# A change to a kernel

A Trainium2 kernel in Tile. Each change is traced through the code before it is run; then its result is given, and at the end why.

## The inputs

From the reference program:

~~~python
D_MODEL = 1024
BATCH = 1
SEQ = 1024
DEPTH = 1
HYENA_WIDTH = D_MODEL // 2
ATTN_WIDTH = D_MODEL - HYENA_WIDTH
ATTN_HEAD_DIM = 64
ATTN_HEADS = ATTN_WIDTH // (2 * ATTN_HEAD_DIM)
IN_WIDTH = 3 * HYENA_WIDTH + 3 * ATTN_WIDTH
FILTER_EMB_DIM = 33
FILTER_ORDER = 64
FILTER_TARGET = 1e-2
FILTER_FAST_DECAY_PCT = 0.3
FILTER_SLOW_DECAY_PCT = 1.5
D_FF = 4 * D_MODEL
ROPE_THETA = 10000.0
Q_BLOCK = 128
NORM_EPS = 1e-6
SUBLN_EPS = 1e-5
kernel_name = 'hybrid_hyena_diffattn_encoder_block'
F32 = jnp.float32
_first_inputs = setup_inputs
_narrow_inputs = setup_inputs
~~~

The reference program's inputs, by name, type and shape:

~~~text
x: float32 [1, 1024, 1024]
attn_pre_gain: float32 [1, 1024]
attn_post_gain: float32 [1, 1024]
w_in: float32 [1, 1024, 3072]
conv_w: float32 [1, 3, 1536]
conv_b: float32 [1, 1536]
filt_w1: float32 [1, 33, 64]
filt_b1: float32 [1, 64]
filt_w2: float32 [1, 64, 64]
filt_b2: float32 [1, 64]
filt_w3: float32 [1, 64, 64]
filt_b3: float32 [1, 64]
filt_w4: float32 [1, 64, 1024]
filt_freq: float32 [1, 64]
filt_bias: float32 [1, 512]
lam_q1: float32 [1, 64]
lam_k1: float32 [1, 64]
lam_q2: float32 [1, 64]
lam_k2: float32 [1, 64]
subln_gain: float32 [1, 128]
w_out: float32 [1, 1024, 1024]
mlp_pre_gain: float32 [1, 1024]
mlp_post_gain: float32 [1, 1024]
w_up: float32 [1, 1024, 4096]
w_down: float32 [1, 4096, 1024]
~~~

## The kernel

This version passes the check below. Parts that the changes do not touch are left out, as marked.

~~~python
import math
from contextlib import ExitStack
import concourse.bass as bass
import concourse.tile as tile
from concourse import mybir
from concourse.masks import make_identity
from concourse._compat import with_exitstack
F32 = mybir.dt.float32
F32R = mybir.dt.float32r
I32 = mybir.dt.int32
AF = mybir.ActivationFunctionType
ALU = mybir.AluOpType
AX = mybir.AxisListType
PSUM = bass.MemoryType.PSUM
P = 128
D = 1024
L = 1024
KT = D // P
HW = 512
NH = 4
DH = 64
NF = 32
EPS = 1e-6
SUB_EPS = 1e-5
DEPTH = 1
MIX0 = (0,)
MIX = (1, 2)
HP = 100
ORDER = (4, 8, "mlp", 5, 9, "s0", 6, 10, "s1", 7, 11)
LAG = 2
STK = 2
SPLIT = 0
VSTEP = {i: (2 * i, 2 * i + 1) for i in range(4)}
PSTEP = (6, 8, 10, 12, 14, 16, 18, 20)
LAG2 = 4
LAM_INIT = 0.8 - 0.6 * math.exp(0.0)
MAGIC = 12582912.0
PI_LO = 3.1415925
# ... lines 39 to 42 left out
def encoder_block(ctx, tc, a, out):
    nc = tc.nc
    mm = nc.tensor.matmul
    act = nc.scalar.activation
    V = nc.vector
    G = nc.gpsimd
    cp = ctx.enter_context(tc.tile_pool(name="cp", bufs=1))
    sm = ctx.enter_context(tc.tile_pool(name="sm", bufs=4))
    S = ctx.enter_context(tc.tile_pool(name="S", bufs=1))
    psum = {}
    def psum_phase(n, **bufs):
        if "ctx" in psum:
            psum["ctx"].__exit__(None, None, None)
        psum["ctx"] = tc.tile_pool(name=f"ps{n}", bufs=1, space=PSUM, reuse_waits="tile")
        psum["pool"] = psum["ctx"].__enter__()
        psum["bufs"] = bufs
    psum_phase(0, b2=2, b1=4)
    NBUF = {"A": 32, "B": 12, "W": 6, "T": 8, "U": 6}
    def slot(tag, shape, dt, name):
        return S.tile(shape, dt, tag=tag, bufs=NBUF[tag], name=name)
    def bank(name, tag="b1"):
        return psum["pool"].tile([P, 512], F32, tag=tag, bufs=psum["bufs"][tag], name=name)
    def bank2(name):
        return psum["pool"].tile([P, 1024], F32, tag="b2", bufs=psum["bufs"]["b2"], name=name)
    def f32(t):
        return t.bitcast(F32)
    def rsqrt(v, n, name):
        r = sm.tile([P, n], F32, tag="rs_r", name=name + "_r")
        h = sm.tile([P, n], F32, tag="rs_h", name=name + "_h")
        t = sm.tile([P, n], F32, tag="rs_t", name=name + "_t")
        V.tensor_scalar(out=r.bitcast(I32), in0=v.bitcast(I32), scalar1=-0.5, scalar2=1597463007.0,
                        op0=ALU.mult, op1=ALU.add)
        V.tensor_scalar(out=h, in0=v, scalar1=-0.5, scalar2=None, op0=ALU.mult)
        for _ in range(3):
            V.tensor_tensor(out=t, in0=r, in1=r, op=ALU.mult)
            V.tensor_tensor(out=t, in0=t, in1=h, op=ALU.mult)
            V.scalar_tensor_tensor(out=r, in0=t, scalar=1.5, in1=r, op0=ALU.add, op1=ALU.mult)
        return r
    def mean_rstd(ssq, n, name):
        v = sm.tile([P, n], F32, tag="rs_v", name=name + "_v")
        r = sm.tile([P, n], F32, tag="rs_r", name=name + "_r")
        t = sm.tile([P, n], F32, tag="rs_t", name=name + "_t")
        act(out=t, in_=ssq, func=AF.Sqrt, scale=1.0 / D, bias=eps_t)
        V.tensor_scalar(out=v, in0=ssq, scalar1=-0.5 / D, scalar2=-0.5 * EPS, op0=ALU.mult, op1=ALU.add)
        V.reciprocal(out=r, in_=t)
        if n == 1:
            V.scalar_tensor_tensor(out=t, in0=r, scalar=v, in1=r, op0=ALU.mult, op1=ALU.mult)
        else:
            V.tensor_tensor(out=t, in0=r, in1=r, op=ALU.mult)
            V.tensor_tensor(out=t, in0=t, in1=v, op=ALU.mult)
        V.scalar_tensor_tensor(out=r, in0=t, scalar=1.5, in1=r, op0=ALU.add, op1=ALU.mult)
        return r
    eps_t = cp.tile([P, 1], F32, name="eps_t")
    V.memset(eps_t, EPS)
    warm = cp.tile([P, 1], F32, name="warm")
    act(out=warm, in_=eps_t, func=AF.Sqrt)
    ident = cp.tile([P, P], F32, name="ident")
    make_identity(nc, ident)
    ones = cp.tile([P, 1], F32, name="ones")
    V.memset(ones, 1.0)
# ... lines 103 to 105 left out
    def load_x(i):
        xt = slot("T", [P, D], F32, f"x{i}")
        nc.sync.dma_start(out=xt, in_=xv[i // 2, i % 2])
        xs.append(xt)
    for i in range(4):
        load_x(i)
# ... lines 112 to 115 left out
    def load_rows():
        nc.sync.dma_start(out=rows[8:44], in_=a["conv_w"].rearrange("o w (k p) -> (o w k) p", p=P))
        nc.sync.dma_start(out=rows[44:56], in_=a["conv_b"].rearrange("o (k p) -> (o k) p", p=P))
        nc.sync.dma_start(out=rows[56:57], in_=a["subln_gain"])
        for n, nm in enumerate(("filt_b1", "filt_b2", "filt_b3", "filt_freq")):
            nc.sync.dma_start(out=rows[57 + n:58 + n].rearrange("o (g f) -> o g f", g=2),
                              in_=a[nm].rearrange("(o g) f -> o g f", g=1).broadcast_to([1, 2, 64]))
    cols = cp.tile([P, 64], F32, name="cols")
    sub8 = cp.tile([P, 1], F32, name="sub8")
    gcols = cp.tile([P, 8], F32, name="gcols")
    def load_cols(t, to):
        n = t.shape[0]
        colp = bank("colp")
        nc.tensor.transpose(out=colp[:, 0:n], in_=t, identity=ident[0:n, 0:n])
        V.tensor_copy(out=to, in_=colp[:, 0:n])
    def pre_gain(k):
        return gcols[:, k:k + 1]
    def conv_w(w, c):
        return cols[:, 8 + w * 12 + c:9 + w * 12 + c]
    def conv_b(c):
        return cols[:, 44 + c:45 + c]
    def col_raw(w, c, name, tag="W"):
        raw = slot(tag, [P, KT, P], F32, name + "_raw")
        nc.sync.dma_start(out=raw, in_=w.rearrange("(k p) n -> p k n", p=P)[:, :, c * P:(c + 1) * P])
        return raw
    def col_split(raw, name, tag="W"):
        return col_split_as(raw, name, tag, [P, KT, P])
    def col_split_as(raw, name, tag, shape):
        hi = slot(tag, shape, F32R, name + "_hi")
        act(out=hi, in_=raw, func=AF.Copy)
        lo = slot(tag, shape, F32R, name + "_lo")
        G.tensor_tensor(out=lo, in0=raw, in1=f32(hi), op=ALU.subtract)
        return hi, lo
    def col_weights(w, c, name, tag="W"):
        return col_split(col_raw(w, c, name, tag), name, tag)
    wcols = {}
    pj = {}
    def project_k(c, hf, k):
        if c not in pj:
            if c not in wcols:
                wcols[c] = col_weights(a["w_in"][0], c, f"wi{c}")
            pj[c] = bank2(f"pj{c}")
        hi, lo = wcols[c]
        for n, (w, s) in enumerate(((hi, 0), (hi, 1), (lo, 0))):
            mm(out=pj[c][:, hf * 512:hf * 512 + 512], lhsT=w[:, k, :], rhs=hT[k][s][hf],
               start=(k == 0 and n == 0), stop=(k == KT - 1 and n == 2))
    def project(c):
        if c not in pj:
            for hf in range(2):
                for k in range(KT):
                    project_k(c, hf, k)
        return pj[c]
    hT = [[[None, None] for _ in range(2)] for _ in range(KT)]
    ssq = cp.tile([P, 8], F32, name="ssq")
    xn = {}
    def square(i):
        xn[i] = slot("U" if i < 4 else "B", [P, D], F32, f"xn{i}")
        act(out=xn[i], in_=xs[i], func=AF.Square, accum_out=ssq[:, i:i + 1])
    def normalize(i0, n):
        r = mean_rstd(ssq[:, i0:i0 + n], n, f"n1_{i0}")
        for i in range(n):
            V.tensor_scalar(out=xn[i0 + i], in0=xs[i0 + i], scalar1=r[:, i:i + 1], scalar2=None, op0=ALU.mult)
    def norm_t(hf, k):
        tp = bank(f"n1t{hf}_{k}")
        for i in range(4):
            nc.tensor.transpose(out=tp[:, i * P:(i + 1) * P], in_=xn[4 * hf + i][:, k * P:(k + 1) * P], identity=ident)
        hi = slot("A", [P, 512], F32R, f"hT{k}_{hf}_0")
        lo = slot("A", [P, 512], F32R, f"hT{k}_{hf}_1")
        act(out=hi, in_=tp, func=AF.Identity, scale=pre_gain(k))
        V.scalar_tensor_tensor(out=lo, in0=tp, scalar=pre_gain(k), in1=f32(hi), op0=ALU.mult, op1=ALU.subtract)
        hT[k][0][hf], hT[k][1][hf] = hi, lo
    E = mybir.EngineType
    with tc.manual_schedule(engines={E.PE, E.Activation, E.DVE, E.Pool}):
# ... lines 189 to 199 left out
        wcols[4] = col_split(raws[4], "wi4")
# ... lines 201 to 227 left out
        wcols[9] = col_split(raws[9], "wi9", "B")
        for k in range(KT):
            project_k(8, 1, k)
    def short_conv(c, tag, name):
        pt = project(c)
        o = slot(tag, [P, L], F32, name)
        act(out=o, in_=pt, func=AF.Identity, scale=conv_w(1, c), bias=conv_b(c))
        for (w, od, id_, n) in ((0, 256, 0, 768), (0, 1, 768, 255), (2, 0, 256, 768), (2, 768, 1, 255)):
            V.scalar_tensor_tensor(out=o[:, od:od + n], in0=pt[:, id_:id_ + n], scalar=conv_w(w, c),
                                   in1=o[:, od:od + n], op0=ALU.mult, op1=ALU.add)
        return o
    g_dram = [[tc.dram_tile([P, 2, 512], F32, name=f"gd{u}_{m}") for m in range(2)] for u in range(4)]
    q_dram = [[tc.dram_tile([P, 2, 512], F32, name=f"pq{u}_{m}") for m in range(2)] for u in range(4)]
    fwd_cache = {}
    def load_fwd(kt, name):
        ts = []
        for j in range(4):
            t = slot("B", [P, 2, 2, 2, P], F32R, f"fw{name}{kt}_{j}")
            G.dma_start(out=t.rearrange("p a b c k -> p (a b c k)"), in_=a["c_fwd"][kt, j])
            ts.append(t)
        return ts
    def dft(pt, col, fw, cs, rhs):
        n = 0
        for rt in range(2):
            for (s, o) in ((0, 0), (0, 1), (1, 0)):
                mm(out=pt[:, col:col + 256], lhsT=fw[:, rt, cs, s, :], rhs=rhs(o, rt),
                   start=(n == 0), stop=(n == 5))
                n += 1
    def copy_bank(pt, name):
        t = slot("T", [P, 512], F32, name)
        nc.scalar.copy(out=t, in_=pt)
        return t
    def slots_of(b0, b2, b1, b3, o1, o3, name):
# ... lines 261 to 263 left out
        V.tensor_tensor(out=e[:, 0, :], in0=b0, in1=b2s, op=ALU.add)
        V.tensor_tensor(out=e[:, 1, :], in0=b0, in1=b2s, op=ALU.subtract)
        b3s = copy_bank(b3, f"b3{name}")
        V.tensor_tensor(out=o[:, 0, :], in0=b1, in1=b3s, op=ALU.add)
# ... lines 268 to 274 left out
        X = [slot("T", [P, 2, 512], F32, f"X{m}{name}") for m in range(2)]
# ... lines 276 to 279 left out
    def filter_mlp():
# ... lines 281 to 292 left out
        for n in range(3):
# ... lines 294 to 304 left out
            h = cp.tile([P, 512], F32, tag="gb2", name=f"h{n}") if n == 2 else slot("B", [P, 512], F32, f"h{n}")
            act(out=h, in_=ag, func=AF.Sin)
        h3 = h
        w4sd = cp.tile([P, 2, HW], F32, tag="gb1", name="w4sd")
        V.tensor_tensor(out=w4sd[:, 0, :], in0=w4[:, 0, :], in1=w4[:, 1, :], op=ALU.add)
        V.tensor_tensor(out=w4sd[:, 1, :], in0=w4[:, 0, :], in1=w4[:, 1, :], op=ALU.subtract)
        return h3, w4sd
    def filter_spectrum(hf):
# ... lines 313 to 334 left out
        for kt in range(2):
            fw = load_fwd(kt, f"g{hf}")
            def pair(j, cs, name):
                pt = bank(name)
                dft(pt, 0, fw[j], cs, lambda o, rt: hsd[j][o][:, rt, 0, :])
                dft(pt, 256, fw[j], 1 - cs, lambda o, rt: hsd[j][o][:, rt, 1, :])
                return pt
# ... lines 342 to 348 left out
            X = slots_of(b0, b2, b1, b3, o1, o3, nm)
            for m in range(2):
                nc.sync.dma_start(out=g_dram[2 * kt + hf][m], in_=X[m])
    def conv_unit(kt, hf, fw, uv):
        u = 2 * kt + hf
        c0 = hf * 256
        nm = f"u{hf}{kt}"
# ... lines 356 to 361 left out
        X = slots_of(bs[0], bs[2], bs[1], bs[3], None, None, nm)
        Y = []
# ... lines 364 to 379 left out
        V.tensor_tensor(out=ab[:, 0, :], in0=y0, in1=y1, op=ALU.add)
        V.tensor_tensor(out=ab[:, 1, :], in0=y2, in1=y3, op=ALU.add)
        V.tensor_tensor(out=df[:, 0, :], in0=y0, in1=y1, op=ALU.subtract)
        V.tensor_tensor(out=df[:, 1, 0:256], in0=y3[:, 256:512], in1=y2[:, 256:512], op=ALU.subtract)
        V.tensor_tensor(out=df[:, 1, 256:512], in0=y2[:, 0:256], in1=y3[:, 0:256], op=ALU.subtract)
# ... lines 385 to 417 left out
    def rotary(t, hd):
        pt = project(12 + 4 * t + hd)
        nm = f"r{t}{hd}"
# ... lines 421 to 426 left out
        V.tensor_tensor(out=x_, in0=x_, in1=rope[0], op=ALU.mult)
        V.tensor_tensor(out=y_, in0=y_, in1=rope[1], op=ALU.mult)
        V.tensor_tensor(out=x_, in0=x_, in1=y_, op=ALU.add)
        hi, lo = y_.bitcast(F32R), x_.bitcast(F32R)
        act(out=hi, in_=x_, func=AF.Copy)
        G.tensor_tensor(out=lo, in0=x_, in1=y_, op=ALU.subtract)
        nc.sync.dma_start(out=qk_dram[t][hd][0:4:3], in_=f32(hi))
        nc.sync.dma_start(out=qk_dram[t][hd][1:3], in_=f32(lo))
    fw = None
    for hd in range(NH):
        if hd % 2 == 0:
            fw = load_fwd(hd // 2, "u")
# ... lines 439 to 442 left out
    for c in range(4):
        o = short_conv(c, "U", f"x0_{c}")
        nc.sync.dma_start(out=x0_dram[c], in_=o)
    vv = {}
    def v_weights(pr):
        ws = []
        for kh in range(2):
            nm = f"wv{pr}{kh}"
            raw = slot("B", [P, 4, 256], F32, nm + "_raw")
            nc.sync.dma_start(out=raw, in_=a["w_in"][0].rearrange("(k p) n -> p k n", p=P)[:, 4 * kh:4 * kh + 4, 2560 + pr * 256:2816 + pr * 256])
            ws.append(col_split_as(raw, nm, "B", [P, 4, 256]))
        return ws
    def v_tile(pr, ws, i, pt, col):
        hf, q0 = i // 4, (i % 4) * P
        n = 0
        for k in range(KT):
            for (s, o) in ((0, 0), (1, 0), (0, 1)):
                mm(out=pt[:, col:col + 256], lhsT=hT[k][s][hf][:, q0:q0 + P], rhs=ws[k // 4][o][:, k % 4, :],
                   start=(n == 0), stop=(n == 3 * KT - 1))
                n += 1
    def v_split(pr, i, n, pt):
        if (pr, i // 4) not in vv:
            vv[pr, i // 4] = [slot("B", [P, 4, 256], F32R, f"v{pr}{i // 4}_{s}") for s in range(2)]
        dst = [t[:, i % 4:i % 4 + n, :].rearrange("p i e -> p (i e)") for t in vv[pr, i // 4]]
        act(out=dst[0], in_=pt[:, 0:256 * n], func=AF.Copy)
        V.tensor_tensor(out=dst[1], in0=pt[:, 0:256 * n], in1=f32(dst[0]), op=ALU.subtract)
    wv = [v_weights(0)]
    for i in range(0, 8, 2):
        pt = bank(f"v0_{i}")
        for e in range(2):
            v_tile(0, wv[0], i + e, pt, 256 * e)
        v_split(0, i, 2, pt)
    wv.append(v_weights(1))
    ycat = [[[None, None] for _ in range(2)] for _ in range(8)]
    def ycat_tile(c):
        for hf in range(2):
            for s in range(2):
                ycat[c][hf][s] = slot("A", [P, 512], F32R, f"yc{c}_{hf}{s}")
    inv = {}
    def inverse(j, hf):
        if hf == 0:
            for kt in range(2):
                t = slot("T", [P, 2, 2, 256], F32R, f"inv{j}{kt}")
                G.dma_start(out=t.rearrange("p s o r -> p (s o r)"), in_=a["c_inv"][kt, j])
                inv[j, kt] = t
        pqs = {}
        for kt in range(2):
            raw = slot("A", [P, 512], F32, f"pqr{j}{hf}{kt}")
            nc.sync.dma_start(out=raw, in_=q_dram[2 * kt + hf][j % 2][:, j // 2, :])
            hi = slot("A", [P, 512], F32R, f"pqh{hf}{kt}{j}")
            act(out=hi, in_=raw, func=AF.Copy)
            lo = slot("A", [P, 512], F32R, f"pql{hf}{kt}{j}")
            V.tensor_tensor(out=lo, in0=raw, in1=f32(hi), op=ALU.subtract)
            pqs[kt] = (hi, lo)
        xg = slot("A", [P, 2, 256], F32, f"xg{j}{hf}")
        for cc in range(2):
            nc.sync.dma_start(out=xg[:, cc], in_=x0_dram[2 * hf + cc][:, j * 256:j * 256 + 256])
        th, jj = j // 2, j % 2
        pt = bank(f"iv{hf}{j}", "x")
        for cc in range(2):
            n = 0
            for kt in range(2):
                for cs in range(2):
                    for (s, o) in ((0, 0), (0, 1), (1, 0)):
                        mm(out=pt[:, cc * 256:cc * 256 + 256],
                           lhsT=pqs[kt][s][:, cs * 256 + cc * P:cs * 256 + cc * P + P],
                           rhs=inv[j, kt][:, cs, o, :], start=(n == 0), stop=(n == 11))
                        n += 1
        for cc in range(2):
            c = 2 * hf + cc
            V.scalar_tensor_tensor(out=xg[:, cc, :], in0=pt[:, cc * 256:cc * 256 + 256], scalar=1.0 / 1024.0,
                                   in1=xg[:, cc, :], op0=ALU.mult, op1=ALU.mult)
            d0, d1 = (ycat[c][th][s][:, jj * 256:jj * 256 + 256] for s in range(2))
            act(out=d0, in_=xg[:, cc, :], func=AF.Copy)
            G.tensor_tensor(out=d1, in0=xg[:, cc, :], in1=f32(d0), op=ALU.subtract)
    lamv = slot("B", [P, 4, DH], F32, "lamv")
    for n, nm in enumerate(("lam_q1", "lam_k1", "lam_q2", "lam_k2")):
        nc.sync.dma_start(out=lamv[:, n, :], in_=a[nm].broadcast_to([P, DH]))
    lsum = cp.tile([P, 2], F32, name="lsum")
    lprod = slot("B", [P, 2, DH], F32, "lprod")
    for n in range(2):
        V.tensor_tensor(out=lprod[:, n, :], in0=lamv[:, 2 * n, :], in1=lamv[:, 2 * n + 1, :], op=ALU.mult)
    V.tensor_reduce(out=lsum, in_=lprod, axis=AX.X, op=ALU.add)
    lexp = cp.tile([P, 2], F32, name="lexp")
    act(out=lexp, in_=lsum, func=AF.Exp)
    nlam = cp.tile([P, 1], F32, name="nlam")
    V.tensor_tensor(out=nlam, in0=lexp[:, 1:2], in1=lexp[:, 0:1], op=ALU.subtract)
    V.tensor_scalar(out=nlam, in0=nlam, scalar1=LAM_INIT, scalar2=None, op0=ALU.subtract)
    stacks = {}
    def load_stacks(hd):
        even = hd % 2 == 0
        for c in range(2):
            q = slot("W" if even else "T", [P, L], F32R, f"stQ{hd}{c}")
            k = slot("W" if even else "B", [P, L], F32R, f"stK{hd}{c}")
            G.dma_start(out=q, in_=qk_dram[0][hd][2 * c:2 * c + 2])
            G.dma_start(out=k, in_=qk_dram[1][hd][3 * c:3 * c + 1].broadcast_to([2, DH, L]))
            stacks[hd, "Q", c], stacks[hd, "K", c] = q, k
        k = slot("W" if even else "B", [P, L], F32R, f"stk{hd}")
        G.dma_start(out=k, in_=qk_dram[1][hd][1:3])
        stacks[hd, "k"] = k
    soft = {}
    def scores(hd, qt):
        hf, q0 = qt // 4, (qt % 4) * P
        nm = f"{hd}_{qt}"
        if qt == 0:
            soft[hd, "r0"] = sm.tile([P, 8], F32, tag="r0s", name=f"r0s{hd}")
        r0 = soft[hd, "r0"][:, qt:qt + 1]
        nmax = sm.tile([P, 2], F32, tag="nmax", name="nm" + nm)
        r1 = sm.tile([P, 2], F32, tag="r1", name="r1" + nm)
        pp = []
        with tc.high_priority(offset=HP):
            for c in range(2):
                sp = bank2(f"s{c}_{nm}")
                for kh in range(2):
                    ks = slice(kh * 512, kh * 512 + 512)
                    qs = slice(hf * 512 + q0, hf * 512 + q0 + P)
                    mm(out=sp[:, ks], lhsT=stacks[hd, "Q", c][:, qs], rhs=stacks[hd, "K", c][:, ks], start=True, stop=False)
                    mm(out=sp[:, ks], lhsT=stacks[hd, "Q", c][64 * c:64 * c + 64, qs], rhs=stacks[hd, "k"][64 * c:64 * c + 64, ks],
                       start=False, stop=True)
                V.tensor_reduce(out=nmax[:, c:c + 1], in_=sp, axis=AX.X, op=ALU.max, negate=True)
                pc = slot("U", [P, L], F32, f"p{c}_{nm}")
                act(out=pc, in_=sp, func=AF.Exp, bias=nmax[:, c:c + 1], accum_out=r0 if c == 0 else r1[:, 0:1])
                pp.append(pc)
        V.reciprocal(out=r1[:, 1:2], in_=r1[:, 0:1])
        V.scalar_tensor_tensor(out=r1[:, 1:2], in0=r1[:, 1:2], scalar=nlam, in1=r0, op0=ALU.mult, op1=ALU.mult)
        soft[hd, qt] = (pp, r1)
    def mix(hd, qt):
        pp, r1 = soft[hd, qt]
        mode = MIX0[qt % len(MIX0)] if hd == 0 else MIX[qt % len(MIX)]
        if mode == 0:
            V.scalar_tensor_tensor(out=pp[0], in0=pp[1], scalar=r1[:, 1:2], in1=pp[0], op0=ALU.mult, op1=ALU.add)
        else:
            if mode == 1:
                act(out=pp[1], in_=pp[1], func=AF.Copy, scale=r1[:, 1:2])
            else:
                G.tensor_tensor(out=pp[1], in0=pp[1], in1=r1[:, 1:2].broadcast_to([P, L]), op=ALU.mult)
            G.tensor_tensor(out=pp[0], in0=pp[0], in1=pp[1], op=ALU.add)
    def weights_t(hd, qt):
        hf, qq, q2 = qt // 4, (qt // 2) % 2, qt % 2
        nm = f"{hd}_{qt}"
        pp, r1 = soft[hd, qt]
        if not SPLIT:
            mix(hd, qt)
        if qt % 2 == 0:
            soft[hd, "wt"] = [[slot("T", [P, 4, 256], F32R, f"wt{nm}{s}{g}") for s in range(2)] for g in range(2)]
        wt = soft[hd, "wt"]
        for g in range(2):
            tp = bank(f"wtp{nm}{g}", "t")
            for i in range(4):
                nc.tensor.transpose(out=tp[:, i * P:(i + 1) * P], in_=pp[0][:, (4 * g + i) * P:(4 * g + i + 1) * P], identity=ident)
            tv = tp.rearrange("p (i q) -> p i q", i=4)
            dst = [wt[g][s][:, :, q2 * P:q2 * P + P] for s in range(2)]
            act(out=dst[0], in_=tv, func=AF.Copy)
            V.tensor_tensor(out=dst[1], in0=tv, in1=f32(dst[0]), op=ALU.subtract)
        if q2 == 0:
            return
        if qt % 4 == 1:
            soft[hd, hf, "o"] = cp.tile([P, 2, 512], F32, tag=f"gb{1 + hf}", name=f"os{hd}{hf}")
        osb = soft[hd, hf, "o"]
        op = bank(f"o{hd}{hf}{qq}", "o")
        n = 0
        for k in range(8):
            for (s, o) in ((0, 0), (0, 1), (1, 0)):
                mm(out=op[:, 0:256], lhsT=vv[hd // 2, k // 4][s][:, k % 4, (hd % 2) * P:(hd % 2) * P + P], rhs=wt[k // 4][o][:, k % 4, :], start=(n == 0), stop=(n == 23))
                n += 1
        act(out=osb[:, 0, qq * 256:qq * 256 + 256], in_=op[:, 0:256], func=AF.Copy)
        act(out=osb[:, 1, qq * 256:qq * 256 + 256], in_=op[:, 0:256], func=AF.Square)
    def sublayer_norm(hd, halves):
        n = 4 * len(halves)
        nm = f"sl{hd}{halves[0]}"
        sp = bank("q" + nm, "x")
        v = sm.tile([P, n], F32, tag="rs_v", name="v" + nm)
        for h_, hf in enumerate(halves):
            osb = soft[hd, hf, "o"]
            for i in range(4):
                mm(out=sp[:, 4 * h_ + i:4 * h_ + i + 1], lhsT=osb[:, 1, i * P:(i + 1) * P], rhs=ones, start=True, stop=True)
        r0s = soft[hd, "r0"][:, 4 * halves[0]:4 * halves[0] + n]
        V.scalar_tensor_tensor(out=v, in0=r0s, scalar=SUB_EPS, in1=r0s, op0=ALU.mult, op1=ALU.mult)
        V.scalar_tensor_tensor(out=v, in0=sp[:, 0:n], scalar=1.0 / P, in1=v, op0=ALU.mult, op1=ALU.add)
        r = rsqrt(v, n, nm)
        for h_, hf in enumerate(halves):
            osb = soft[hd, hf, "o"]
            bp = bank(f"b{nm}{hf}", "x")
            for i in range(4):
                mm(out=bp[:, i * P:(i + 1) * P], lhsT=r[:, 4 * h_ + i:4 * h_ + i + 1].broadcast_to([P, P]), rhs=ident,
                   start=True, stop=True)
            V.scalar_tensor_tensor(out=osb[:, 1, :], in0=osb[:, 0, :], scalar=sub8, in1=bp, op0=ALU.mult, op1=ALU.mult)
            if hf == 0:
                ycat_tile(4 + hd)
            yd = ycat[4 + hd][hf]
            act(out=yd[0], in_=osb[:, 1, :], func=AF.Copy)
            G.tensor_tensor(out=yd[1], in0=osb[:, 1, :], in1=f32(yd[0]), op=ALU.subtract)
    wo = []
    def out_weights(k):
        tag = "BBBTUUUB"[k]
        hi = slot(tag, [P, D], F32R, f"wo_hi{k}")
        lo = slot(tag, [P, D], F32R, f"wo_lo{k}")
        for h_ in range(2):
            sl = slice(h_ * 512, h_ * 512 + 512)
            raw = sm.tile([P, 512], F32, tag="gr", bufs=2, name=f"wo_raw{k}{h_}")
            nc.sync.dma_start(out=raw, in_=a["w_out"][0, k * P:(k + 1) * P, sl])
            act(out=hi[:, sl], in_=raw, func=AF.Copy)
            G.tensor_tensor(out=lo[:, sl], in0=raw, in1=f32(hi[:, sl]), op=ALU.subtract)
        wo.append((hi, lo))
    psum_phase(1, b2=2, t=2, o=1, x=1)
    load_stacks(0)
    pieces = [(j, hf) for j in range(4) for hf in range(2)]
    todo, mixes = [], []
    for hd in range(NH):
        for qt in range(8):
            scores(hd, qt)
            if SPLIT and mixes:
                mix(*mixes.pop(0))
            if len(todo) >= DEPTH:
                weights_t(*todo.pop(0))
            todo.append((hd, qt))
            mixes.append((hd, qt))
            if hd == 0 and qt in VSTEP:
                pt = bank(f"v1_{qt}", "x")
                for n, i in enumerate(VSTEP[qt]):
                    v_tile(1, wv[1], i, pt, 256 * n)
                v_split(1, VSTEP[qt][0], len(VSTEP[qt]), pt)
            if hd == 0 and qt == 5:
                for c in range(4):
                    ycat_tile(c)
            if qt == 2 and hd > 0:
                sublayer_norm(hd - 1, (0, 1))
            if qt == 6 and hd == NH - 1:
                sublayer_norm(hd, (0,))
            if (8 * hd + qt) in PSTEP:
                inverse(*pieces.pop(0))
            if qt == STK and hd + 1 < NH:
                load_stacks(hd + 1)
            if hd == NH - 1 and qt >= 4:
                out_weights(qt - 4)
    assert not pieces
    if SPLIT:
        mix(*mixes.pop(0))
    for t_ in todo:
        weights_t(*t_)
    for k in range(4, KT):
        out_weights(k)
    sublayer_norm(NH - 1, (1,))
    gb1 = cp.tile([P, D], F32, tag="gb1", name="gb1")
    nc.sync.dma_start(out=gb1, in_=a["attn_post_gain"].broadcast_to([P, D]))
    gb2 = cp.tile([P, D], F32, tag="gb2", name="gb2")
# ... lines 689 to 692 left out
    for i in range(8):
        hf = i // 4
        q0 = (i % 4) * P
        if i % 4 == 0:
            if hf == 0:
                for pr in range(4):
                    ts = [slot("T" if pr < 3 else "B", [P, 2, 512], F32R, f"h2T{hf}{pr}{s}") for s in range(2)]
                    for e in range(2):
                        h2T[hf][2 * pr + e] = [t[:, e, :] for t in ts]
            else:
                for k in range(KT):
                    h2T[hf][k] = [slot("A", [P, 512], F32R, f"h2T{hf}{k}{s}") for s in range(2)]
        if i >= 6:
            wcols["up", i - 6] = col_weights(a["w_up"][0], i - 6, f"wu{i - 6}")
        pt = bank2(f"mix{i}")
        for c in range(8):
            for n, (s, o) in enumerate(((0, 0), (0, 1), (1, 0))):
                for mh in range(2):
                    sl = slice(mh * 512, mh * 512 + 512)
                    mm(out=pt[:, sl], lhsT=ycat[c][hf][s][:, q0:q0 + P], rhs=wo[c][o][:, sl],
                       start=(c == 0 and n == 0), stop=(c == 7 and n == 2))
        xt = slot("W", [P, D], F32, f"xr{i}")
        nc.sync.dma_start(out=xt, in_=xv[i // 2, i % 2])
        t = slot("B", [P, D], F32, f"mt{i}")
        sq = sm.tile([P, 2], F32, tag="sq", name=f"sq{i}")
        act(out=t, in_=pt, func=AF.Square, accum_out=sq[:, 0:1])
        r = mean_rstd(sq[:, 0:1], 1, f"pn{i}")
        V.tensor_tensor(out=t, in0=pt, in1=gb1, op=ALU.mult)
        V.scalar_tensor_tensor(out=xt, in0=t, scalar=r, in1=xt, op0=ALU.mult, op1=ALU.add)
        nc.sync.dma_start(out=x1_dram[i], in_=xt)
        act(out=t, in_=xt, func=AF.Square, accum_out=sq[:, 1:2])
        r = mean_rstd(sq[:, 1:2], 1, f"n2{i}")
        V.tensor_tensor(out=t, in0=xt, in1=gb2, op=ALU.mult)
        V.tensor_scalar(out=t, in0=t, scalar1=r, scalar2=None, op0=ALU.mult)
        for g in range(2):
            tp = bank(f"n2t{i}{g}")
            for k in range(4):
                nc.tensor.transpose(out=tp[:, k * P:(k + 1) * P], in_=t[:, (4 * g + k) * P:(4 * g + k + 1) * P], identity=ident)
            for k in range(4):
                tv = tp[:, k * P:(k + 1) * P]
                dst = [h2T[hf][4 * g + k][s][:, q0:q0 + P] for s in range(2)]
                act(out=dst[0], in_=tv, func=AF.Copy)
                V.tensor_tensor(out=dst[1], in0=tv, in1=f32(dst[0]), op=ALU.subtract)
    gb3 = cp.tile([P, D], F32, tag="gb1", name="gb3")
    nc.sync.dma_start(out=gb3, in_=a["mlp_post_gain"].broadcast_to([P, D]))
    yacc = [[slot("A", [P, 512], F32, f"ya{i}{mh}") for mh in range(2)] for i in range(8)]
    NC = NF // 4
    for c in range(NC):
        wd, gs = [], []
        for ft in range(4):
            f = 4 * c + ft
            hi, lo = wcols["up", f] if f < 2 else col_weights(a["w_up"][0], f, f"wu{f}")
            pt = bank2(f"up{f}")
            gt = [slot("B", [P, L], F32R, f"g{f}_{s}") for s in range(2)]
            for hf in range(2):
                sl = slice(hf * 512, hf * 512 + 512)
                for k in range(KT):
                    for n, (w, s) in enumerate(((hi, 0), (hi, 1), (lo, 0))):
                        mm(out=pt[:, sl], lhsT=w[:, k, :], rhs=h2T[hf][k][s],
                           start=(k == 0 and n == 0), stop=(k == KT - 1 and n == 2))
                gr = sm.tile([P, 512], F32, tag="gr", bufs=2, name=f"gr{f}{hf}")
                act(out=gr, in_=pt[:, sl], func=AF.Relu)
                V.tensor_tensor(out=gr, in0=pt[:, sl], in1=gr, op=ALU.mult)
                act(out=gt[0][:, sl], in_=gr, func=AF.Copy)
                V.tensor_tensor(out=gt[1][:, sl], in0=gr, in1=f32(gt[0][:, sl]), op=ALU.subtract)
            gs.append(gt)
            raw = slot("U", [P, D], F32, f"wd_raw{f}")
            nc.sync.dma_start(out=raw, in_=a["w_down"][0, f * P:(f + 1) * P, :])
            tag = "BTUU"[ft]
            wh = slot(tag, [P, D], F32R, f"wd_hi{f}")
            act(out=wh, in_=raw, func=AF.Copy)
            wl = slot(tag, [P, D], F32R, f"wd_lo{f}")
            G.tensor_tensor(out=wl, in0=raw, in1=f32(wh), op=ALU.subtract)
            wd.append((wh, wl))
        for i in range(8):
            q0 = i * P
            pd = [bank(f"dn{c}_{i}_{mh}") for mh in range(2)]
            order = [(ft, n, mh) for ft in range(4) for n in range(3) for mh in range(2)]
            if c == NC - 1 and i == 7:
                order.sort(key=lambda o_: o_[2])
            for ft, n, mh in order:
                if True:
                    s, o = ((0, 0), (0, 1), (1, 0))[n]
                    if True:
                        mm(out=pd[mh], lhsT=gs[ft][s][:, q0:q0 + P], rhs=wd[ft][o][:, mh * 512:mh * 512 + 512],
                           start=(ft == 0 and n == 0), stop=(ft == 3 and n == 2))
            for mh in range(2):
                ys = yacc[i][mh]
                if c == 0:
                    nc.scalar.copy(out=ys, in_=pd[mh])
                else:
                    V.tensor_tensor(out=ys, in0=pd[mh], in1=ys, op=ALU.add)
            if c == NC - 1:
                xt = slot("W", [P, D], F32, f"xo{i}")
                nc.sync.dma_start(out=xt, in_=x1_dram[i])
                t = slot("W", [P, D], F32, f"ot{i}")
                sq = sm.tile([P, 2], F32, tag="sq", name=f"so{i}")
                for mh in range(2):
                    act(out=t[:, mh * 512:mh * 512 + 512], in_=yacc[i][mh], func=AF.Square, accum_out=sq[:, mh:mh + 1])
                V.tensor_tensor(out=sq[:, 0:1], in0=sq[:, 0:1], in1=sq[:, 1:2], op=ALU.add)
                for mh in range(2):
                    sl = slice(mh * 512, mh * 512 + 512)
                    eng = V if i == 7 and mh == 1 else G
                    eng.tensor_tensor(out=t[:, sl], in0=yacc[i][mh], in1=gb3[:, sl], op=ALU.mult)
                r = mean_rstd(sq[:, 0:1], 1, f"on{i}")
                for mh in range(2):
                    sl = slice(mh * 512, mh * 512 + 512)
                    V.scalar_tensor_tensor(out=xt[:, sl], in0=t[:, sl], scalar=r, in1=xt[:, sl], op0=ALU.mult, op1=ALU.add)
                    nc.sync.dma_start(out=ov[i // 2, i % 2][:, sl], in_=xt[:, sl])
    psum["ctx"].__exit__(None, None, None)
def _round12(x):
    import numpy as np
    u = np.ascontiguousarray(x, np.float32).view(np.uint32).astype(np.uint64)
    u = (u + 0x7FF + ((u >> 12) & 1)) & ~np.uint64(0xFFF)
    return u.astype(np.uint32).view(np.float32)
# ... lines 808 to 817 left out
        for cs, m in enumerate((np.cos(ang), np.sin(ang))):
# ... lines 819 to 843 left out
_INS = ["x", "attn_pre_gain", "attn_post_gain", "w_in", "conv_w", "conv_b", "filt_w1", "filt_b1", "filt_w2", "filt_b2",
        "filt_w3", "filt_b3", "filt_w4", "filt_freq", "filt_bias", "lam_q1", "lam_k1", "lam_q2", "lam_k2", "subln_gain",
        "w_out", "mlp_pre_gain", "mlp_post_gain", "w_up", "w_down"]
def kernel(**inputs):
# ... lines 848 to 854 left out
    for name, v in host.items():
        arrays[f"in_{name}_dram"] = v
        args[name] = nc.dram_tensor(f"in_{name}_dram", v.shape, mybir.dt.from_np(v.dtype), kind="ExternalInput").ap()
    out = nc.dram_tensor("out_0_dram", (1, L, D), F32, kind="ExternalOutput").ap()
# ... lines 859 to 863 left out
~~~

## The check

Each version is built for the chip and then run in the instruction-level simulator with its race detector on. The run must end, and the outputs must be finite and agree with the reference within bounds. A version can fail by a data race, a semaphore race, a deadlock, NaN or inf, wrong values, a read of memory that it has not written, or a refusal by the build. The simulator fills memory that was never written with NaN and refuses most reads of bytes that still belong to an earlier tile. Tile gives a tile its slot at its first write; tiles of one tag take their slots in the order in which the code first writes them, while other ready work may be reordered; a deadlock over slots is found when the kernel is built.

## Change 1, to the kernel above

~~~diff
--- before.py
+++ after.py
@@ -28,10 +28,14 @@
 HP = 100
 ORDER = (4, 8, "mlp", 5, 9, "s0", 6, 10, "s1", 7, 11)
 LAG = 2
-STK = 2
-SPLIT = 0
+STK = 3
+LATE = 0
+TK = 2
+WSTEP = (25, 26, 27, 28, 29)
+ET = mybir.EngineType
+MAN = {ET.PE, ET.Activation, ET.DVE, ET.Pool}
 VSTEP = {i: (2 * i, 2 * i + 1) for i in range(4)}
-PSTEP = (6, 8, 10, 12, 14, 16, 18, 20)
+PSTEP = (7, 9, 11, 13, 15, 17, 19, 21)
 LAG2 = 4
 LAM_INIT = 0.8 - 0.6 * math.exp(0.0)
 MAGIC = 12582912.0
@@ -73,10 +77,14 @@
         V.tensor_scalar(out=r.bitcast(I32), in0=v.bitcast(I32), scalar1=-0.5, scalar2=1597463007.0,
                         op0=ALU.mult, op1=ALU.add)
         V.tensor_scalar(out=h, in0=v, scalar1=-0.5, scalar2=None, op0=ALU.mult)
+        yield
         for _ in range(3):
             V.tensor_tensor(out=t, in0=r, in1=r, op=ALU.mult)
+            yield
             V.tensor_tensor(out=t, in0=t, in1=h, op=ALU.mult)
+            yield
             V.scalar_tensor_tensor(out=r, in0=t, scalar=1.5, in1=r, op0=ALU.add, op1=ALU.mult)
+            yield
         return r
     def mean_rstd(ssq, n, name):
         v = sm.tile([P, n], F32, tag="rs_v", name=name + "_v")
@@ -479,24 +487,30 @@
             for s in range(2):
                 ycat[c][hf][s] = slot("A", [P, 512], F32R, f"yc{c}_{hf}{s}")
     inv = {}
-    def inverse(j, hf):
+    pqs = {}
+    def inverse_load(j, hf):
         if hf == 0:
             for kt in range(2):
                 t = slot("T", [P, 2, 2, 256], F32R, f"inv{j}{kt}")
                 G.dma_start(out=t.rearrange("p s o r -> p (s o r)"), in_=a["c_inv"][kt, j])
                 inv[j, kt] = t
-        pqs = {}
         for kt in range(2):
             raw = slot("A", [P, 512], F32, f"pqr{j}{hf}{kt}")
             nc.sync.dma_start(out=raw, in_=q_dram[2 * kt + hf][j % 2][:, j // 2, :])
             hi = slot("A", [P, 512], F32R, f"pqh{hf}{kt}{j}")
-            act(out=hi, in_=raw, func=AF.Copy)
             lo = slot("A", [P, 512], F32R, f"pql{hf}{kt}{j}")
-            V.tensor_tensor(out=lo, in0=raw, in1=f32(hi), op=ALU.subtract)
-            pqs[kt] = (hi, lo)
+            pqs[j, hf, kt] = (hi, lo, raw)
         xg = slot("A", [P, 2, 256], F32, f"xg{j}{hf}")
         for cc in range(2):
             nc.sync.dma_start(out=xg[:, cc], in_=x0_dram[2 * hf + cc][:, j * 256:j * 256 + 256])
+        pqs[j, hf] = xg
+    def inverse_split(j, hf):
+        for kt in range(2):
+            hi, lo, raw = pqs[j, hf, kt]
+            act(out=hi, in_=raw, func=AF.Copy)
+            V.tensor_tensor(out=lo, in0=raw, in1=f32(hi), op=ALU.subtract)
+    def inverse(j, hf):
+        xg = pqs[j, hf]
         th, jj = j // 2, j % 2
         pt = bank(f"iv{hf}{j}", "x")
         for cc in range(2):
@@ -505,13 +519,14 @@
                 for cs in range(2):
                     for (s, o) in ((0, 0), (0, 1), (1, 0)):
                         mm(out=pt[:, cc * 256:cc * 256 + 256],
-                           lhsT=pqs[kt][s][:, cs * 256 + cc * P:cs * 256 + cc * P + P],
+                           lhsT=pqs[j, hf, kt][s][:, cs * 256 + cc * P:cs * 256 + cc * P + P],
                            rhs=inv[j, kt][:, cs, o, :], start=(n == 0), stop=(n == 11))
                         n += 1
         for cc in range(2):
-            c = 2 * hf + cc
             V.scalar_tensor_tensor(out=xg[:, cc, :], in0=pt[:, cc * 256:cc * 256 + 256], scalar=1.0 / 1024.0,
                                    in1=xg[:, cc, :], op0=ALU.mult, op1=ALU.mult)
+        for cc in range(2):
+            c = 2 * hf + cc
             d0, d1 = (ycat[c][th][s][:, jj * 256:jj * 256 + 256] for s in range(2))
             act(out=d0, in_=xg[:, cc, :], func=AF.Copy)
             G.tensor_tensor(out=d1, in0=xg[:, cc, :], in1=f32(d0), op=ALU.subtract)
@@ -541,69 +556,75 @@
         G.dma_start(out=k, in_=qk_dram[1][hd][1:3])
         stacks[hd, "k"] = k
     soft = {}
-    def scores(hd, qt):
+    def score(n, c):
+        hd, qt = divmod(n, 8)
         hf, q0 = qt // 4, (qt % 4) * P
         nm = f"{hd}_{qt}"
-        if qt == 0:
-            soft[hd, "r0"] = sm.tile([P, 8], F32, tag="r0s", name=f"r0s{hd}")
-        r0 = soft[hd, "r0"][:, qt:qt + 1]
-        nmax = sm.tile([P, 2], F32, tag="nmax", name="nm" + nm)
-        r1 = sm.tile([P, 2], F32, tag="r1", name="r1" + nm)
-        pp = []
-        with tc.high_priority(offset=HP):
-            for c in range(2):
-                sp = bank2(f"s{c}_{nm}")
-                for kh in range(2):
-                    ks = slice(kh * 512, kh * 512 + 512)
-                    qs = slice(hf * 512 + q0, hf * 512 + q0 + P)
-                    mm(out=sp[:, ks], lhsT=stacks[hd, "Q", c][:, qs], rhs=stacks[hd, "K", c][:, ks], start=True, stop=False)
-                    mm(out=sp[:, ks], lhsT=stacks[hd, "Q", c][64 * c:64 * c + 64, qs], rhs=stacks[hd, "k"][64 * c:64 * c + 64, ks],
-                       start=False, stop=True)
-                V.tensor_reduce(out=nmax[:, c:c + 1], in_=sp, axis=AX.X, op=ALU.max, negate=True)
-                pc = slot("U", [P, L], F32, f"p{c}_{nm}")
-                act(out=pc, in_=sp, func=AF.Exp, bias=nmax[:, c:c + 1], accum_out=r0 if c == 0 else r1[:, 0:1])
-                pp.append(pc)
+        if c == 0:
+            if qt == 0:
+                soft[hd, "r0"] = sm.tile([P, 8], F32, tag="r0s", name=f"r0s{hd}")
+            soft["m", n] = sm.tile([P, 2], F32, tag="nmax", name="nm" + nm)
+            soft["r", n] = sm.tile([P, 2], F32, tag="r1", name="r1" + nm)
+            soft["p", n] = []
+        nmax = soft["m", n]
+        sp = bank2(f"s{c}_{nm}")
+        for kh in range(2):
+            ks = slice(kh * 512, kh * 512 + 512)
+            qs = slice(hf * 512 + q0, hf * 512 + q0 + P)
+            mm(out=sp[:, ks], lhsT=stacks[hd, "Q", c][:, qs], rhs=stacks[hd, "K", c][:, ks], start=True, stop=False)
+            mm(out=sp[:, ks], lhsT=stacks[hd, "Q", c][64 * c:64 * c + 64, qs], rhs=stacks[hd, "k"][64 * c:64 * c + 64, ks],
+               start=False, stop=True)
+        V.tensor_reduce(out=nmax[:, c:c + 1], in_=sp, axis=AX.X, op=ALU.max, negate=True)
+        pc = slot("U", [P, L], F32, f"p{c}_{nm}")
+        act(out=pc, in_=sp, func=AF.Exp, bias=nmax[:, c:c + 1],
+            accum_out=soft[hd, "r0"][:, qt:qt + 1] if c == 0 else soft["r", n][:, 0:1])
+        soft["p", n].append(pc)
+    def ratio(n):
+        hd, qt = divmod(n, 8)
+        r1 = soft["r", n]
         V.reciprocal(out=r1[:, 1:2], in_=r1[:, 0:1])
-        V.scalar_tensor_tensor(out=r1[:, 1:2], in0=r1[:, 1:2], scalar=nlam, in1=r0, op0=ALU.mult, op1=ALU.mult)
-        soft[hd, qt] = (pp, r1)
-    def mix(hd, qt):
-        pp, r1 = soft[hd, qt]
-        mode = MIX0[qt % len(MIX0)] if hd == 0 else MIX[qt % len(MIX)]
-        if mode == 0:
+        V.scalar_tensor_tensor(out=r1[:, 1:2], in0=r1[:, 1:2], scalar=nlam, in1=soft[hd, "r0"][:, qt:qt + 1],
+                               op0=ALU.mult, op1=ALU.mult)
+    def mode(n):
+        return MIX0[n % len(MIX0)] if n < 8 else MIX[n % len(MIX)]
+    def mix(n):
+        pp, r1 = soft["p", n], soft["r", n]
+        if mode(n) == 0:
             V.scalar_tensor_tensor(out=pp[0], in0=pp[1], scalar=r1[:, 1:2], in1=pp[0], op0=ALU.mult, op1=ALU.add)
         else:
-            if mode == 1:
+            if mode(n) == 1:
                 act(out=pp[1], in_=pp[1], func=AF.Copy, scale=r1[:, 1:2])
             else:
                 G.tensor_tensor(out=pp[1], in0=pp[1], in1=r1[:, 1:2].broadcast_to([P, L]), op=ALU.mult)
             G.tensor_tensor(out=pp[0], in0=pp[0], in1=pp[1], op=ALU.add)
-    def weights_t(hd, qt):
-        hf, qq, q2 = qt // 4, (qt // 2) % 2, qt % 2
-        nm = f"{hd}_{qt}"
-        pp, r1 = soft[hd, qt]
-        if not SPLIT:
-            mix(hd, qt)
-        if qt % 2 == 0:
-            soft[hd, "wt"] = [[slot("T", [P, 4, 256], F32R, f"wt{nm}{s}{g}") for s in range(2)] for g in range(2)]
-        wt = soft[hd, "wt"]
+    def weights_t(n):
+        q2 = n % 2
+        if q2 == 0:
+            soft["wt", n // 2] = [[slot("T", [P, 4, 256], F32R, f"wt{n}{s}{g}") for s in range(2)] for g in range(2)]
+        wt = soft["wt", n // 2]
+        tps = []
         for g in range(2):
-            tp = bank(f"wtp{nm}{g}", "t")
+            tp = bank(f"wtp{n}{g}", "t")
             for i in range(4):
-                nc.tensor.transpose(out=tp[:, i * P:(i + 1) * P], in_=pp[0][:, (4 * g + i) * P:(4 * g + i + 1) * P], identity=ident)
-            tv = tp.rearrange("p (i q) -> p i q", i=4)
+                nc.tensor.transpose(out=tp[:, i * P:(i + 1) * P], in_=soft["p", n][0][:, (4 * g + i) * P:(4 * g + i + 1) * P], identity=ident)
+            tps.append(tp)
+        for g in range(2):
+            tv = tps[g].rearrange("p (i q) -> p i q", i=4)
             dst = [wt[g][s][:, :, q2 * P:q2 * P + P] for s in range(2)]
             act(out=dst[0], in_=tv, func=AF.Copy)
             V.tensor_tensor(out=dst[1], in0=tv, in1=f32(dst[0]), op=ALU.subtract)
-        if q2 == 0:
-            return
-        if qt % 4 == 1:
+    def values(m):
+        hd, hf, qq = m // 4, (m // 2) % 2, m % 2
+        wt = soft["wt", m]
+        if qq == 0:
             soft[hd, hf, "o"] = cp.tile([P, 2, 512], F32, tag=f"gb{1 + hf}", name=f"os{hd}{hf}")
         osb = soft[hd, hf, "o"]
         op = bank(f"o{hd}{hf}{qq}", "o")
         n = 0
         for k in range(8):
             for (s, o) in ((0, 0), (0, 1), (1, 0)):
-                mm(out=op[:, 0:256], lhsT=vv[hd // 2, k // 4][s][:, k % 4, (hd % 2) * P:(hd % 2) * P + P], rhs=wt[k // 4][o][:, k % 4, :], start=(n == 0), stop=(n == 23))
+                mm(out=op[:, 0:256], lhsT=vv[hd // 2, k // 4][s][:, k % 4, (hd % 2) * P:(hd % 2) * P + P],
+                   rhs=wt[k // 4][o][:, k % 4, :], start=(n == 0), stop=(n == 23))
                 n += 1
         act(out=osb[:, 0, qq * 256:qq * 256 + 256], in_=op[:, 0:256], func=AF.Copy)
         act(out=osb[:, 1, qq * 256:qq * 256 + 256], in_=op[:, 0:256], func=AF.Square)
@@ -618,8 +639,10 @@
                 mm(out=sp[:, 4 * h_ + i:4 * h_ + i + 1], lhsT=osb[:, 1, i * P:(i + 1) * P], rhs=ones, start=True, stop=True)
         r0s = soft[hd, "r0"][:, 4 * halves[0]:4 * halves[0] + n]
         V.scalar_tensor_tensor(out=v, in0=r0s, scalar=SUB_EPS, in1=r0s, op0=ALU.mult, op1=ALU.mult)
+        yield
         V.scalar_tensor_tensor(out=v, in0=sp[:, 0:n], scalar=1.0 / P, in1=v, op0=ALU.mult, op1=ALU.add)
-        r = rsqrt(v, n, nm)
+        yield
+        r = yield from rsqrt(v, n, nm)
         for h_, hf in enumerate(halves):
             osb = soft[hd, hf, "o"]
             bp = bank(f"b{nm}{hf}", "x")
@@ -632,57 +655,85 @@
             yd = ycat[4 + hd][hf]
             act(out=yd[0], in_=osb[:, 1, :], func=AF.Copy)
             G.tensor_tensor(out=yd[1], in0=osb[:, 1, :], in1=f32(yd[0]), op=ALU.subtract)
-    wo = []
-    def out_weights(k):
-        tag = "BBBTUUUB"[k]
-        hi = slot(tag, [P, D], F32R, f"wo_hi{k}")
-        lo = slot(tag, [P, D], F32R, f"wo_lo{k}")
+            yield
+    wo = {}
+    def out_weights(k, eng):
+        tag = "WWWBBUUU"[k]
+        wo[k] = [slot(tag, [P, D], F32R, f"wo{k}{s}") for s in range(2)]
+        hi, lo = wo[k]
         for h_ in range(2):
             sl = slice(h_ * 512, h_ * 512 + 512)
             raw = sm.tile([P, 512], F32, tag="gr", bufs=2, name=f"wo_raw{k}{h_}")
             nc.sync.dma_start(out=raw, in_=a["w_out"][0, k * P:(k + 1) * P, sl])
             act(out=hi[:, sl], in_=raw, func=AF.Copy)
-            G.tensor_tensor(out=lo[:, sl], in0=raw, in1=f32(hi[:, sl]), op=ALU.subtract)
-        wo.append((hi, lo))
+            eng.tensor_tensor(out=lo[:, sl], in0=raw, in1=f32(hi[:, sl]), op=ALU.subtract)
     psum_phase(1, b2=2, t=2, o=1, x=1)
+    pieces = [(j, hf) for j in range(4) for hf in range(2)]
+    slow = []
+    def tick(k=TK):
+        for _ in range(k):
+            if slow:
+                try:
+                    next(slow[0])
+                except StopIteration:
+                    slow.pop(0)
     load_stacks(0)
-    pieces = [(j, hf) for j in range(4) for hf in range(2)]
-    todo, mixes = [], []
-    for hd in range(NH):
-        for qt in range(8):
-            scores(hd, qt)
-            if SPLIT and mixes:
-                mix(*mixes.pop(0))
-            if len(todo) >= DEPTH:
-                weights_t(*todo.pop(0))
-            todo.append((hd, qt))
-            mixes.append((hd, qt))
-            if hd == 0 and qt in VSTEP:
-                pt = bank(f"v1_{qt}", "x")
-                for n, i in enumerate(VSTEP[qt]):
-                    v_tile(1, wv[1], i, pt, 256 * n)
-                v_split(1, VSTEP[qt][0], len(VSTEP[qt]), pt)
-            if hd == 0 and qt == 5:
+    NQ = 8 * NH
+    with tc.manual_schedule(engines=MAN):
+        for n in range(NQ + 3):
+            if n < NQ:
+                score(n, 0)
+                tick()
+                score(n, 1)
+                tick()
+            if n == 32:
+                tick(20)
+            if n % 2 == 0 and n >= 4:
+                if n % 8 == 4:
+                    tick(20)
+                values(n // 2 - 2)
+                tick()
+            if n < NQ and not LATE:
+                ratio(n)
+                mix(n)
+            if 0 <= n - 2 < NQ:
+                weights_t(n - 2)
+                tick()
+            if n < NQ and LATE:
+                ratio(n)
+                mix(n)
+            if n < 4:
+                pt = bank(f"v1_{n}", "x")
+                for e in range(2):
+                    v_tile(1, wv[1], 2 * n + e, pt, 256 * e)
+                v_split(1, 2 * n, 2, pt)
+            if n in (STK, 8 + STK, 16 + STK):
+                load_stacks(n // 8 + 1)
+            if n == 5:
                 for c in range(4):
                     ycat_tile(c)
-            if qt == 2 and hd > 0:
-                sublayer_norm(hd - 1, (0, 1))
-            if qt == 6 and hd == NH - 1:
-                sublayer_norm(hd, (0,))
-            if (8 * hd + qt) in PSTEP:
-                inverse(*pieces.pop(0))
-            if qt == STK and hd + 1 < NH:
-                load_stacks(hd + 1)
-            if hd == NH - 1 and qt >= 4:
-                out_weights(qt - 4)
-    assert not pieces
-    if SPLIT:
-        mix(*mixes.pop(0))
-    for t_ in todo:
-        weights_t(*t_)
-    for k in range(4, KT):
-        out_weights(k)
-    sublayer_norm(NH - 1, (1,))
+            if n in PSTEP:
+                i = PSTEP.index(n)
+                if i == 0:
+                    inverse_load(*pieces[0])
+                    inverse_split(*pieces[0])
+                inverse(*pieces[i])
+            if n + 1 in PSTEP and n + 1 != PSTEP[0]:
+                inverse_split(*pieces[PSTEP.index(n + 1)])
+            if n + 2 in PSTEP and n + 2 != PSTEP[0]:
+                inverse_load(*pieces[PSTEP.index(n + 2)])
+            if n % 8 == 2 and n >= 10:
+                slow.append(sublayer_norm(n // 8 - 1, (0, 1) if n < 32 else (1,)))
+            if n == 30:
+                slow.append(sublayer_norm(NH - 1, (0,)))
+            if n in WSTEP:
+                out_weights(WSTEP.index(n), G)
+            tick()
+        values(NQ // 2 - 1)
+    for k in range(5, KT):
+        out_weights(k, V)
+    for _ in sublayer_norm(NH - 1, (1,)):
+        pass
     gb1 = cp.tile([P, D], F32, tag="gb1", name="gb1")
     nc.sync.dma_start(out=gb1, in_=a["attn_post_gain"].broadcast_to([P, D]))
     gb2 = cp.tile([P, D], F32, tag="gb2", name="gb2")
@@ -702,8 +753,8 @@
             else:
                 for k in range(KT):
                     h2T[hf][k] = [slot("A", [P, 512], F32R, f"h2T{hf}{k}{s}") for s in range(2)]
-        if i >= 6:
-            wcols["up", i - 6] = col_weights(a["w_up"][0], i - 6, f"wu{i - 6}")
+        if i == 6:
+            wcols["up", 0] = col_weights(a["w_up"][0], 0, "wu0", "B")
         pt = bank2(f"mix{i}")
         for c in range(8):
             for n, (s, o) in enumerate(((0, 0), (0, 1), (1, 0))):
@@ -711,7 +762,7 @@
                     sl = slice(mh * 512, mh * 512 + 512)
                     mm(out=pt[:, sl], lhsT=ycat[c][hf][s][:, q0:q0 + P], rhs=wo[c][o][:, sl],
                        start=(c == 0 and n == 0), stop=(c == 7 and n == 2))
-        xt = slot("W", [P, D], F32, f"xr{i}")
+        xt = slot("T", [P, D], F32, f"xr{i}")
         nc.sync.dma_start(out=xt, in_=xv[i // 2, i % 2])
         t = slot("B", [P, D], F32, f"mt{i}")
         sq = sm.tile([P, 2], F32, tag="sq", name=f"sq{i}")
@@ -741,7 +792,7 @@
         wd, gs = [], []
         for ft in range(4):
             f = 4 * c + ft
-            hi, lo = wcols["up", f] if f < 2 else col_weights(a["w_up"][0], f, f"wu{f}")
+            hi, lo = wcols["up", f] if f < 1 else col_weights(a["w_up"][0], f, f"wu{f}")
             pt = bank2(f"up{f}")
             gt = [slot("B", [P, L], F32R, f"g{f}_{s}") for s in range(2)]
             for hf in range(2):
~~~

### Trace

1. The hunks, in order.
   - Constants: `STK` becomes 3, `PSTEP` becomes 7..21 odd, and `WSTEP`, `TK` and `MAN` are new.
   - `rsqrt` gains yields.
   - `inverse` splits into load, split and compute (tags A, T, x).
   - `scores` becomes `score(n, c)` plus `ratio` (b2, U, sm).
   - `mix`, `weights_t` and `values` are indexed by a flat number (T, t, o, cp gb1/gb2).
   - `sublayer_norm` becomes a generator (x, sm, A).
   - `out_weights` takes an engine and has tags "WWWBBUUU".
   - The attention loop runs n = 0..34 under `manual_schedule`, with `tick`.
   - The tail runs `out_weights` 5..7 and one norm.
   - `wu0` moves to B, `xr` moves to T, and only `f < 1` is prefetched.

2. `rsqrt` now returns a generator. The printed caller is `r = yield from rsqrt(v, n, nm)`, and `mean_rstd` has its own body without it. Nexts for halves (0,1): next 1 writes the q bank and v, next 2 reads the q bank, next 3 does r and h, nexts 4 to 12 the nine Newton operations, 13 and 14 one half each, and 15 stops. The arithmetic is the same.

3. Inverse schedule. At n=7, piece 0 is loaded, split and computed, then piece 1 is loaded (9 is in `PSTEP`). At n=8 piece 1 is split. At n=9 `inverse` takes piece 1, then piece 2 is loaded. The last piece is loaded at n=19, split at 20 and computed at 21. Every key `pqs[j, hf, kt]` and `pqs[j, hf]` is set before it is read. `inv[j, kt]` is filled by the hf=0 load, one piece before hf=1. Closed.

4. With engines held in code order, the question is whether any first write needs a slot whose last reader comes later in the code. Tag T has 8 slots.
   - At n=2 `weights_t(0)` takes 4 slots.
   - At n=3 stQ1 takes 2, and at n=7 inv0 takes 2, which makes 8.
   - At n=4 `values(0)` precedes `weights_t(2)`, so the four wt slots recycle in order.
   - At n=9 `inverse(0,1)` precedes the load of inv1.
   - At n=19 stQ3 needs 2. stQ1 was last read at n=15, so 4 + 2 (inv3) + 2 = 8.

   The fit is exact, and each releasing reader is earlier in the code.

5. Tag U has 6. At `score(n,1)` the live tiles are p0(n-2), p0(n-1), p0(n) and p1(n), which is four. p1 of earlier steps ends at `mix`. After n=33 none remain, and wo5..7 take 6.

6. Tag W has 6. Stacks of head 0 use 5 and are last read at n=7. Head 2 reloads at n=11 and is last read at n=23. wo0..2 take 6 at n=25..27. `xr` has left W, so nothing asks for it until `wu1`, after the mixing matmuls.

7. Tag B has 12. vv[0] takes 4, the hi/lo pairs of wv[1] take 4 and vv[1] takes 4, all live at n=2..3. lamv and lprod are finished in earlier code. At n=3 the three stK1/stk1 tiles come after that step's `v_tile`, the last reader of wv[1]. At n=19 vv[0] is free, since `values(7)` ran at n=18. At n=28..29: 4 (vv[1]) + 3 + 4 = 11.

8. Tag A has 32. hT is last read at n=3. Each inverse piece needs 6 + xg = 7, and the next load follows the previous compute. At n=21 the total is 16 (ycat 0-3) + 8 (ycat 4, 5) + 7 = 31. ycat 6 and 7 arrive after n=26 and bring it to 32. Closed.

9. PSUM in phase 1 is 4+2+1+1 = 8 banks. `weights_t` now fills both t banks before reading either. Two buffers exist, and the previous pair was read in the previous call. The o bank is filled and read inside `values`.

10. Tag x has one bank, and a q bank is held across a yield. Could `inverse` ask for x between? DVE would then wait on an inverse matmul ahead of the read that frees the bank. Norms are appended at n = 10, 18, 26, 30 and 34, after `inverse` in the step. The `tick()` that follows makes two nexts. If `slow` was empty, q is written and read in that one tick.
    - From n=10: 2 nexts, n=11 gives 8, and n=12 gives 4 and then `tick(20)`, so the norm is finished.
    - Likewise by n=20 and n=28.
    - The n=30 norm ends at n=32's `tick(20)`.

    The queue is therefore empty at each append. The bp banks live within one next. Closed.

11. cp tags gb1 and gb2 have one buffer. `values(4)` at n=12 creates os10 on gb1, and the norm reading os00 ends in the `tick(20)` just above it. `values(6)` at n=16 creates os11, later still. Head 3 follows the same pattern: n=28 is preceded by its tick.

12. Final trips: n=32 runs `values(14)` and `weights_t(30)`, n=33 runs `weights_t(31)`, and n=34 runs `values(34//2-2)`, which is `values(15)`. At n=34 `n % 8 == 2` also appends `sublayer_norm(3, (1,))`, and the tick makes two nexts. After the loop `values(NQ // 2 - 1)` runs `values(15)` again, and a fresh norm runs in full. Does the repetition spoil data?

13. The second `values(15)` has qq=1, so no new os tile is made. It reads wt15 and vv[1], whose slots nobody has taken. It rewrites osb columns 256..511 with the same sums and squares. The abandoned generator stopped after its q read. Its step that overwrites `osb[:, 1, :]` comes at next 13 and never runs, so the squares are intact and its q bank is released. Its v tile holds one of 4 rs_v slots and has no later reader. The fresh norm recomputes everything. The work is redundant and the values right.

14. The repeat reuses the tile names `o311`, `qsl31` and `vsl31`. Tile lets tiles of one tag share slots, and these three pass their tag explicitly, so the repeated names do not change the slots. No printed line demands unique names.

15. `wo` is a dict with keys 0..4 from `WSTEP` and 5..7 after the loop, read as `wo[c][o]`. The gr tag has 2 buffers, each freed by the lo subtract in the same call. `V.tensor_tensor` on raw and hi is SBUF only with both inputs from partition 0, so the Trainium skill's different-quadrant hazard for VectorE does not arise. The Pool operations named `G` touch no PSUM.

16. Output stage. T holds h2T 6 + xr 2 = 8, and xr0 is freed by its own step. B holds wo3/wo4 4 + h2T 2 + wu0 3, which leaves 3 for mt. In the MLP, B needs h2T 2 + g 8 + wd 2 = 12. The wu0 pair ends with f=0's matmuls, when only 2+2+2+2 = 8 are live. ft=1 weights take T's last 2. U needs 4 + raw = 5.

17. Ordering of r0, r1 and p: `ratio(n)` follows both exps, `mix(n)` follows `ratio(n)`, and `weights_t(n)` runs two steps later. nmax and r1 have 4 buffers and need one step. For heads 0 to 2 `sublayer_norm(hd)` starts after `values(4*hd+3)` at n=8hd+10, in the same step and earlier; for head 3 the norm of half 0 starts at n=30, after `values(13)` in the same step.

18. Weighing: no printed access lacks its writer, and every slot's last reader precedes the next first write. The riskiest place is the single x bank held across a yield, closed by `TK = 2` on an empty `slow`. Next is the doubled `values(15)`, closed because the abandoned norm stops before overwriting the squares. The residual doubt is lines 689 to 692 and the builder's view of repeated names. The forecast is a pass.

Verdict before the run: it passes the check (chance of passing: 82 in 100).

### Result

The version passed the check.

## Why change 1 passed

A near version deadlocked:

~~~text
DeadlockException: Deadlock detected!
Tile wo_raw10_5244 (needed by I-5245, InstDMACopy from kernel.py::665) is waiting for a slot of tag 'gr' of pool 'sm' (bufs=2); all of that tag's slots are held by wo_raw00_5161, wo_raw01_5165.
Tile stk1_3229 (needed by I-3230, InstDMACopy from kernel.py::554) is waiting for a slot of tag 'B' of pool 'S' (bufs=12); all of that tag's slots are held by stK10_3222, stK11_3226, v00_0_2851, v00_1_2852, v01_0_2955, v01_1_2956, v10_0_3124, v10_1_3125, wv10_hi_3012, wv10_lo_3014, wv11_hi_3018, wv11_lo_3020.
[cut]
~~~

From that version to this one (the hunks that bear on the fault; 7 others are left out):

~~~diff
--- before.py
+++ after.py
@@ -29,6 +29,8 @@
 ORDER = (4, 8, "mlp", 5, 9, "s0", 6, 10, "s1", 7, 11)
 LAG = 2
-STK = 2
+STK = 3
 LATE = 0
+TK = 2
+WSTEP = (25, 26, 27, 28, 29)
 ET = mybir.EngineType
 MAN = {ET.PE, ET.Activation, ET.DVE, ET.Pool}
@@ -694,6 +697,4 @@
                 ratio(n)
                 mix(n)
-            if n in (STK, 8 + STK, 16 + STK):
-                load_stacks(n // 8 + 1)
             if 0 <= n - 2 < NQ:
                 weights_t(n - 2)
@@ -707,4 +708,6 @@
                     v_tile(1, wv[1], 2 * n + e, pt, 256 * e)
                 v_split(1, 2 * n, 2, pt)
+            if n in (STK, 8 + STK, 16 + STK):
+                load_stacks(n // 8 + 1)
             if n == 5:
                 for c in range(4):
~~~

The tightest place is tag `B`, with 12 slots, around the first `load_stacks`. When the four tiles of `wv[1]` are last read by `v_tile` at n=3, `vv[0]` holds 4, `vv[1]` holds 4 and `wv[1]` holds 4: exactly 12. `STK = 3`, with `load_stacks(n // 8 + 1)` placed after `v_split(1, 2 * n, 2, pt)`, asks for `stK10`, `stK11` and `stk1` only after that last reader in code order.

The near version called it at n=2, before `weights_t` and the step's `v_tile`. Its message lists the result: 4 tiles `v00`/`v01`, 2 tiles `v10`, 4 `wv1` tiles and `stK10`, `stK11` make 12, and `stk1` waits. The `v11` pair, first written by `v_split` at n=2, comes after `stk1` in tag order. That split must also empty the single `x` bank before the n=3 `v_tile` can run, and only that `v_tile` frees `wv[1]`. This closes the cycle. The rule is the stated one: tiles of a tag are first written in code order.

The `gr` line is likely downstream: the `wo_raw` loads ran ahead on the sync queue while their readers sat behind the blockage. The build found the cycle, so no program existed.

On a chip. No chip run of this version is shown, and a pass in the simulator leaves that open.

The trace in hindsight. The forecast was right. Step 7 decided it: "the three stK1/stk1 tiles come after that step's `v_tile`", with the 4+4+4 count. Step 18 ranked the `x` bank across a yield as riskiest and did not name tag `B` around the first `load_stacks` of the loop, where the near version broke. Step 14 rested on a guess about repeated names, and step 18 left lines 689 to 692 open; the pass settles both for the checker. Step 11's `tick(20)` also matters: without it and with one next per tick, the norm appended at n=10 would have had 7 of its 15 nexts when `values(4)` wants `gb1`, likely a further deadlock. That was not run alone, and the printed lines do not show whether the near version had this fault too.

To carry over. When a load is moved inside a loop whose engines are held in code order, count the live tiles of its tag at that exact trip. Check that the last reader of each slot it needs stands earlier in the code, and that no first write queued behind it feeds that reader.
